# A change to a kernel

A Trainium2 kernel in raw Bass. Each change is traced through the code before it is run; then its result is given, and at the end why.

## The inputs

From the reference program:

~~~python
D_MODEL = 1024
BATCH = 1
SEQ = 256
DEPTH = 2
PLE_DIM = 256
N_MIXERS = 2
D_FF = 2816
FFN_HALF = 0.5
MLA_HEADS = 16
MLA_Q_RANK = 512
MLA_KV_RANK = 256
MLA_NOPE = 64
MLA_ROPE = 32
MLA_V = 64
ROPE_THETA = 10000.0
FOX_HEADS = 16
FOX_HEAD_DIM = 64
Q_BLOCK = 128
EPS = 1e-6
N_MLA_LAYERS = (DEPTH + N_MIXERS - 1) // N_MIXERS
N_FOX_LAYERS = DEPTH // N_MIXERS
DEPTH_2 = 1
BRANCH_W = D_MODEL // 2
POOL_WINDOWS = (2, 4, 8, 16)
N_POOL_GROUPS = len(POOL_WINDOWS)
POOL_GROUP_W = BRANCH_W // N_POOL_GROUPS
DILATED_GROUPS = ((128, 1), (512, 4), (2048, 16))
N_ATT_GROUPS = len(DILATED_GROUPS)
HEAD_DIM = 64
HEADS_PER_GROUP = BRANCH_W // HEAD_DIM
N_ATT_HEADS = N_ATT_GROUPS * HEADS_PER_GROUP
QKV_W = N_ATT_HEADS * HEAD_DIM
NUM_BUCKETS = 32
MAX_DISTANCE = 1024
IN_W = 2 * BRANCH_W + 3 * QKV_W + BRANCH_W + 2 * D_MODEL
RMS_EPS = 1e-6
NEG_INF = -1e30
_drawn_inputs = setup_inputs
def setup_inputs(seed=0):
    out = dict(first_inputs(seed))
    for name, value in second_inputs(seed + 1).items():
        if name != "x":
            out[name + "_2"] = value
    return out
def setup_inputs(seed=0):
    import zlib
    import numpy as np
    out = dict(_drawn_inputs(seed))
    spreads = {}
    factors = {'mla_g_q_lat': 3.292,
     'mla_g_qn': 3.404,
     'mla_g_kn': 3.43,
     'fox_g_qn': 3.068,
     'fox_g_kn': 2.706,
     'norm_gain_2': 3.971,
     'b_gate_2': 28.701,
     'rel_bias_2': 4.641,
     'pool_scale_2': 3.137}
    for name, (base, spread) in spreads.items():
        noise = np.random.default_rng([zlib.crc32(name.encode()), seed]).standard_normal(out[name].shape)
        drawn = base * np.exp(spread * noise) if base else spread * noise
        out[name] = __import__('jax').numpy.asarray(drawn.astype(out[name].dtype))
    for name, factor in factors.items():
        out[name] = (out[name] * factor).astype(out[name].dtype)
    return out
~~~

## The kernel

This version passes the check below. Parts that the changes do not touch are left out, as marked.

~~~python
from contextlib import ExitStack
import numpy as np
import concourse.bass as bass
from concourse import mybir
F32 = mybir.dt.float32
F32R = mybir.dt.float32r
BF16 = mybir.dt.bfloat16
I32 = mybir.dt.int32
ALU = mybir.AluOpType
ACT = mybir.ActivationFunctionType
AX = mybir.AxisListType.X
P = 128
S = 256
NT = S // P
D = 1024
DK = D // P
# ... lines 17 to 19 left out
H = 16
# ... lines 21 to 27 left out
RING = 4
GC = 2048
# ... lines 30 to 49 left out
def plan():
    sizes = {
        "norm": (0, 0, (1, 1, 1, 1), (4, 4, 4, 4)),
# ... lines 53 to 59 stand in the diff
               tuple([n + 2 * (b == 3) for b, n in enumerate(U_FILLS)])),
    }
    order = [("n0", "norm"), ("f0", "ffn_t"), ("n1", "norm"), ("mla", "mla"), ("n2", "norm"),
             ("f1", "ffn_p"), ("n3", "norm"), ("p0", "ple"), ("n4", "norm"), ("f2", "ffn"), ("n5", "norm"),
             ("fox", "fox"), ("n6", "norm"), ("f3", "ffn_p"), ("n7", "norm"), ("p1", "ple"), ("n8", "norm"),
             ("b2", "b2")]
# ... lines 66 to 75 left out
PLAN, NGROUPS = plan()
QUAD = 32
BATCHES = ((0, 3), (3, 6), (6, 9), (9, 11))
BATCH_PART = {3: (0, 0, 5), 4: (0, 5, 10), 5: (0, 10, 16), 6: (1, 0, 5), 7: (1, 5, 10), 8: (1, 10, 16),
# ... lines 80 to 82 left out
    before = {"mla": (1, 1, 1, 0), "fox": (0, 0, 0, 3), "b2": (0, 0, 0, 2)}
    return {n: tuple([a + b for a, b in zip(PLAN[n][x], before[n])] for x in (2, 3)) for n in before}
HEADS = heads_at()
TABLE_AT = (2, 4, 6)
S_FILL = 10
OT_READS = tuple(HEADS["mla"][1][b] + H for b in range(4))
OT_FILLS = tuple(HEADS["mla"][0][b] + (H // 2, H // 2, H, H)[b] for b in range(4))
SHARE_FILLS = (2, 2, 1, 1)
B2_END = tuple(HEADS["b2"][1][b] + U_FILLS[b] + SHARE_FILLS[b] for b in range(4))
PAIRS = H // 2
# ... lines 93 to 103 left out
def build(nc, I, out):
    with ExitStack() as ctx:
        def sem(name):
            return ctx.enter_context(nc.semaphore(name))
# ... lines 108 to 115 left out
        wh = sb("wh", [P, RING, GC], F32R)
        wl = sb("wl", [P, RING, GC], F32R)
        h = sb("h", [P, NT, D])
        hn = sb("hn", [P, NT, D])
        x_at = top[0]
        xh = sb("xh", [P, DK, S], F32R)
        xl = sb("xl", [P, DK, S], F32R)
        ident = sb("ident", [P, P])
# ... lines 124 to 176 left out
        probs = x("probs", [P, 2, 3 * P], offset=o_l + 4 * 1024)
# ... lines 178 to 248 left out
        s_a = hn[:, 0, :].rearrange("p (t n) -> p t n", t=NT)
        s_b = hn[:, 1, :].rearrange("p (t n) -> p t n", t=NT)
        acc_t = ctx.enter_context(nc.psum_tensor("acc", [P, NT, 2, 512], F32))
        M = ctx.enter_context(nc.psum_tensor("misc", [P, 4, 512], F32))
# ... lines 253 to 256 left out
        def acc(q, t):
            return acc_t[:, t, q % 2, :]
        x_in = [sem(f"x_in{t}") for t in range(NT)]
        ident_in = sem("ident_in")
        gains_in = sem("gains_in")
# ... lines 262 to 267 stand in the diff
        piece_hi = sem("piece_hi")
        piece_lo = sem("piece_lo")
        warm_set = sem("warm_set")
        hi_done = sem("hi_done")
        lo_done = sem("lo_done")
        w_used = sem("w_used")
        acc_ready = sem("acc_ready")
        acc_read = [sem(f"acc_read{i}") for i in range(2)]
        m_ready = [sem(f"m_ready{i}") for i in range(4)]
        m_read = [sem(f"m_read{i}") for i in range(4)]
# ... lines 278 to 304 left out
        rin_done = sem("rin_done")
# ... lines 306 to 332 left out
        def acc_reads(q):
            return 2 * (q // 2) + 2
        def tile_ready(eng, q, t, g, i=0, di=0):
            if t == 0 or g is None:
                eng.wait_ge(acc_ready, q + 1 + di * i)
            else:
                eng.wait_ge(w_used, g + 1 + 2 * di * i)
# ... lines 340 to 360 left out
        def _(sp):
# ... lines 362 to 366 left out
            def fetch(g, parts, i=0):
                room(g, i)
                for dst, src in parts:
                    sp.dma_start(dst, src).then_inc(raw_in[g % RING], 16)
            def tall(g, w, row, col, n=512):
                dst = raw[:, g % RING, 0:4 * n].rearrange("p (k n) -> p k n", k=4)
                src = w[row:row + 512, col:col + n].rearrange("(k p) n -> p k n", p=P)
                fetch(g, [(dst[:, 2 * j:2 * j + 2, :], src[:, 2 * j:2 * j + 2, :]) for j in range(2)])
            def wide(g, w, row, col=0):
                dst = raw[:, g % RING, :].rearrange("p (k n) -> p k n", k=2)
                src = w[row:row + 256, col:col + D].rearrange("(k p) n -> p k n", p=P)
                fetch(g, [(dst[:, j:j + 1, :], src[:, j:j + 1, :]) for j in range(2)])
            def gate_up(g, w, k, c, i=0):
                dst = raw[:, g % RING, :].rearrange("p (k u n) -> p k u n", k=4, u=2)
# ... lines 381 to 426 left out
            for n, c in enumerate(FOX_CHUNKS):
                for k in range(2):
                    tall(g + fox_group(n) + k, I["fox_w_in"][0], 512 * k, 512 * c)
                if n == 0:
                    dst = raw[:, (g + 2) % RING, 0:DK * H].rearrange("p (k n) -> p k n", k=DK)
# ... lines 432 to 445 left out
            for n in range(2):
                sp.dma_start(by_position(n), hn[RUN * n:RUN * n + RUN, 0, :]).then_inc(y_out, 16)
            sp.wait_ge(y_done, NT + 1)
            sp.dma_start(by_position(2), hn[0:RUN, 1, :]).then_inc(y_out, 16)
            sp.wait_ge(y_out, 16 * 2 * NT)
        def rows_ready(eng, r, t):
# ... lines 452 to 455 left out
            else:
# ... lines 457 to 459 left out
                eng.wait_ge(acc_read[q % 2], acc_reads(q) - 1 + t)
        def x_cols(x, r, k, t):
            if r == 8:
                x = zh if x is xh else zl
# ... lines 464 to 472 left out
        SMALL = 10
        TURN_AT = {"n1": 4}
# ... lines 475 to 481 stand in the diff
            pe.wait_ge(warm_set, 1)
            for _ in range(9):
                pe.matmul(acc(1, 1), warm[:, 0:P], warm[:, P:P + 512], start=True, stop=True)
            def wait_group(g, i=0):
                pe.wait_ge(lo_done, g - 1 + RING * i)
            def open_acc(q, i=0):
                if q >= 2:
                    pe.wait_ge(acc_read[q % 2], acc_reads(q - 2) + 2 * i)
            def open_tile(q, t):
                if q >= 2:
                    pe.wait_ge(acc_read[q % 2], acc_reads(q - 2) - 1 + t)
            def open_m(b, reads):
                if reads:
                    pe.wait_ge(m_read[b], reads)
            def products(dst, hi, lo, rhs_h, rhs_l, first, last):
# ... lines 497 to 499 left out
            def tall_group(g, q, ah_, al_, k0, kts, n, first, last, x_wait=None):
# ... lines 501 to 512 left out
                mm.then_inc(w_used, 1)
            def wide_tile(g, q, t, ah_, al_, k0, first, last, between=None, x_wait=None):
                s = g % RING
                for k in range(2):
                    if x_wait:
                        x_wait(t, k0 + k)
                    if between and k == 1:
                        between()
                    xa = ah_[:, k0 + k, t * P:(t + 1) * P]
                    xb = al_[:, k0 + k, t * P:(t + 1) * P]
                    st, en = first and k == 0, last and k == 1
                    for n in range(2):
                        r = slice(k * D + n * 512, k * D + (n + 1) * 512)
                        pe.matmul(acc(q + n, t), xa, wh[:, s, r], start=st, stop=False)
                        pe.matmul(acc(q + n, t), xa, wl[:, s, r], start=False, stop=False)
                    for n in range(2):
                        r = slice(k * D + n * 512, k * D + (n + 1) * 512)
                        mm = pe.matmul(acc(q + n, t), xb, wh[:, s, r], start=False, stop=en)
                        if en and t == 0:
                            mm.then_inc(acc_ready, 1)
                if t == NT - 1:
                    mm.then_inc(w_used, 1)
            def wide_first(g, q, ah_, al_):
# ... lines 536 to 544 left out
                mm.then_inc(w_used, 1)
            def wide_stage(g0, q, ah_, al_, kts, k_first=0, x_wait=None, between=None, tiled=False,
# ... lines 547 to 550 left out
                last = kts // 2 - 1
                for t in range(NT):
# ... lines 553 to 555 left out
                    for j in range(last + 1):
                        if t == 0 and j != by_half:
                            wait_group(g0 + j)
                        wide_tile(g0 + j, q, t, ah_, al_, k_first + 2 * j, j == 0, j == last,
                                  between if t and j == last else None, x_wait)
            def turn(b, cols, src, rows=P, m=ident):
                return pe.transpose(M[0:rows, b, cols], src, m[:, :])
# ... lines 563 to 571 left out
            def turn_h(name, r):
                def work():
                    rows_ready(pe, r, 0)
                    turn_rows(name, 0)
                return work
# ... lines 577 to 592 left out
            def first_fill(name, r, g, q, n=512):
                ready = x_wait(name)
                for t in range(NT):
                    open_tile(q, t)
                    for k in range(DK):
# ... lines 598 to 611 left out
                        if t == NT - 1 and k % 4 == 3:
                            mm.then_inc(w_used, 1)
            def ffn(name, nname, r, after, r_after, with_p=None):
# ... lines 615 to 629 left out
                for c in range(FCH):
# ... lines 631 to 647 left out
                    if g0 == 0 and c in TABLE_AT:
                        j = TABLE_AT.index(c)
                        pe.wait_ge(const_ready, 1)
                        open_m(3, r0[3] + j)
# ... lines 652 to 656 left out
            def heads(ready):
                base = HEADS["mla"][1]
                sq = PLAN["mla"][1] + S_FILL
                def turned(i):
                    ready(i)
                    tb, tn = i % 2, i // 2
                    open_m(tb, base[tb] + 2 * tn)
                    for t in range(NT):
                        turn(tb, slice(t * P, (t + 1) * P), qn[:, t, i * DQ:(i + 1) * DQ], DQ)
# ... lines 666 to 678 stand in the diff
                    pe.matmul(sc[:, 2 * P:3 * P], identb[:, :], causal[:, P:2 * P],
                              start=False, stop=True).then_inc(acc_ready, 1)
                def probabilities(j):
                    pe.wait_ge(acc_read[(sq + j) % 2], acc_reads(sq + j))
                    open_m(2, base[2] + j)
                    for n in range(3):
                        mm = turn(2, slice(n * P, (n + 1) * P), probs[:, j % 2, n * P:(n + 1) * P])
                    mm.then_inc(m_ready[2], 1)
                def values(j):
                    pe.wait_ge(m_read[2], base[2] + j + 1)
                    open_m(3, base[3] + j)
                    blocks = [[(0, 0)], [(1, 0), (2, 1)]]
                    for t in range(NT):
                        for n, (col, kt) in enumerate(blocks[t]):
                            mm = pe.matmul(M[:, 3, t * HD:(t + 1) * HD], pT[:, j % 2, col * P:(col + 1) * P],
# ... lines 694 to 704 stand in the diff
                        values(i - 3)
                def begin():
                    turned(0)
                    turned(1)
                    scores(0)
                    turned(2)
                    scores(1)
                    turned(3)
                    scores(2)
                    probabilities(0)
                    turned(4)
                    scores(3)
# ... lines 717 to 719 left out
                    probabilities(2)
                    values(1)
                    scores(4)
# ... lines 723 to 758 stand in the diff
            ffn("f0", "n0", 0, "n1", 1)
            g, q, f, r = PLAN["mla"]
            first_fill("n1", 1, g, q, LAT - QR)
            def turn_latents(ks, fill):
                pe.wait_ge(acc_read[fill % 2], acc_reads(fill))
                for k in ks:
                    if k % 2 == 0:
                        open_m(k // 2, r[k // 2])
                    for t in range(NT):
                        o = (k % 2) * S + t * P
                        mm = turn(k // 2, slice(o, o + P), lat[:, t, k * P:(k + 1) * P])
                    if k % 2:
                        mm.then_inc(m_ready[k // 2], 1)
            open_acc(q + 1)
# ... lines 773 to 782 left out
            def keys_values(c):
# ... lines 784 to 787 left out
                for n in range(2):
                    fill = q + MLA_KV_FILL[c] + n
                    open_acc(fill)
                    for t in range(NT):
# ... lines 792 to 795 left out
                        mm.then_inc(acc_ready if t == 0 else (kv_ready, w_used)[n], 1)
                    if c + n == 0:
                        turn_latents(range(4), q + 1)
            for c in range(2):
                keys_values(c)
                for n in (2 * c, 2 * c + 1):
                    open_acc(q + MLA_Q_FILL[n])
# ... lines 803 to 805 left out
            def mla_ready(i):
                if i % 8 == 0:
                    pe.wait_ge(q_rotated, i // 8 + 1)
                    pe.wait_ge(heads_ready, NT * (i // 8 + 1))
                    fill = q + MLA_KV_FILL[i // 8] + 1
# ... lines 811 to 837 stand in the diff
                fr = PLAN["f1" if name == "p0" else "f3"][3][2]
                ready = x_wait(nname)
                def gate_wait(t, k):
# ... lines 841 to 848 left out
                wide_stage(g, q, xh, xl, DK, 0, gate_wait, None, True, 2)
# ... lines 850 to 852 left out
                for t in range(NT):
                    for n in range(2):
# ... lines 855 to 864 left out
                        mm.then_inc(acc_ready if t == 0 else (proj_ready, w_used)[n], 1)
# ... lines 866 to 869 left out
            def even(i):
                if i < PAIRS:
                    fill = q + fox_fill(1 if i < PAIRS // 2 else 4)
                    if i % (PAIRS // 2) == 0:
                        pe.wait_ge(acc_read[fill % 2], acc_reads(fill))
# ... lines 875 to 880 left out
                if 0 <= j < PAIRS:
                    fill = q + fox_fill(2 if j < PAIRS // 2 else 5)
                    if j % (PAIRS // 2) == 0:
                        pe.wait_ge(acc_read[fill % 2], acc_reads(fill))
# ... lines 885 to 937 left out
            mm.then_inc(w_used, 1)
# ... lines 939 to 1084 left out
            for c in range(len(B2_CHUNKS)):
# ... lines 1086 to 1091 left out
                for k in range(2):
# ... lines 1093 to 1097 left out
                    if w == 1:
# ... lines 1099 to 1101 left out
                        for n in range(NT):
                            dst = M[0:1, 3, n * P:(n + 1) * P].rearrange("p (a t j) -> p a t j", a=2, t=NT)
# ... lines 1104 to 1183 left out
        def _(act):
            act.dma_start(ident[:, :], I["c_mats"][0]).then_inc(ident_in, 16)
            act.dma_start(gains[:, :], I["gains"]).then_inc(gains_in, 16)
            done = [2]
# ... lines 1188 to 1208 left out
            def split_to(n):
                for g in range(done[0], min(n, NGROUPS)):
                    split(g)
                done[0] = max(done[0], min(n, NGROUPS))
# ... lines 1213 to 1258 left out
            def ffn(name, r):
# ... lines 1260 to 1268 left out
                def round_a(c):
                    batch = [n for n, (a, b) in enumerate(BATCHES) if a <= c < b][0]
                    act.wait_ge(turned_done, len(BATCHES) * FIRST_SILU[name] + batch + 1)
                    act.activation(ah[:, 2 * c:2 * c + 2, :], aT[:, 2 * c:2 * c + 2, :], ACT.Copy).then_inc(ah_done, 1)
# ... lines 1273 to 1324 left out
            def square_keys(c):
                act.wait_ge(table_out, 16)
                for t in range(NT):
                    for n in range(2):
                        fill = q + MLA_KV_FILL[c] + n
                        act.wait_ge(acc_read[fill % 2], acc_reads(fill))
                    act.activation(sqb[:, t, 1024 * c:1024 * c + 512].rearrange("p (h d) -> p h d", d=NOPE),
                                   kn4[:, t, 8 * c:8 * c + 8, 0:NOPE], ACT.Square).then_inc(heads_sq, 1)
            def square_queries(c, t):
                w = slice(768 * c, 768 * c + 768)
                q = PLAN["mla"][1]
                for n in (2 * c, 2 * c + 1):
                    fill = q + MLA_Q_FILL[n]
                    act.wait_ge(acc_read[fill % 2], acc_reads(fill))
# ... lines 1339 to 1362 left out
            act.activation(rs[:, 0, 0:1], gains[:, 0:1], ACT.Exp)
            queries(3)
            def heads():
                f, _ = HEADS["mla"]
                sq = PLAN["mla"][1] + S_FILL
                def copy_queries(i):
                    tb, tn = i % 2, i // 2
                    act.wait_ge(m_ready[tb], f[tb] + tn + 1)
                    if i >= 2:
                        act.wait_ge(acc_ready, sq + i - 1)
                    act.activation(qkT[0:DQ, i % 2, 0:S], M[0:DQ, tb, 0:S], ACT.Copy,
                                   scale=headg[0:DQ, 0:1]).then_inc(m_read[tb], 1)
                def exponentials(j):
                    act.wait_ge(max_done, j + 1)
# ... lines 1377 to 1390 stand in the diff
                    exponentials(0)
                    copy_queries(3)
                    exponentials(1)
# ... lines 1394 to 1397 left out
                    exponentials(3)
                    square_queries(1, 1)
                    split_half(0)
# ... lines 1401 to 1419 stand in the diff
            def ple(name, nname, r, after, r_after):
                g, q, _, _ = PLAN[name]
                def sigmoids(t):
# ... lines 1423 to 1445 left out
            def even(i):
                if i < PAIRS:
                    act.wait_ge(m_ready[0], hf[0] + 2 * i + 1)
                    act.activation(qTf[:, :], M[:, 0, 0:S], ACT.Copy, scale=headg[:, 2:3]).then_inc(m_read[0], 1)
                if 0 <= i - 2 < PAIRS:
                    j = i - 2
                    act.wait_ge(m_ready[3], hf[3] + 2 * j + 2)
                    act.activation(of(j), M[:, 3, 0:S], ACT.Copy).then_inc(m_read[3], 1)
            def odd(i):
                if 0 <= i - 2 < PAIRS:
                    j = i - 2
                    act.wait_ge(m_read[2], hr[2] + 2 * j + 2)
                    act.activation(oh[:, j, :], of(j), ACT.Copy).then_inc(oh_done, 1)
                j = i - 1
                if 0 <= j < PAIRS:
                    act.wait_ge(m_ready[3], hf[3] + 2 * j + 1)
                    act.activation(pTf[:, 1, :], M[:, 3, 0:3 * P], ACT.Copy).then_inc(m_read[3], 1)
                if i < PAIRS:
                    for lane in range(2):
                        act.wait_ge(m_read[lane], hr[lane] + 2 * i + 2)
                        for t, (a, b) in enumerate(((0, P), (P, 3 * P))):
                            part = prf[:, i % 2, lane, a:b]
# ... lines 1468 to 1474 left out
            for n, c in enumerate(FOX_CHUNKS):
                w, fill = fox_group(n), q + fox_fill(n)
                for k in range(2 if n else 0):
                    split_to(g + w + k + 3)
                    if n == 1 and k == 0:
# ... lines 1480 to 1482 left out
                        act.activation(fl[:, 1, :, :], fl[:, 1, :, :], ACT.Exp, scale=-1.0).then_inc(forget_exp, 1)
# ... lines 1484 to 1487 left out
                for t in range(NT):
# ... lines 1489 to 1500 left out
                    if n == 0:
                        if t == 0:
                            act.wait_ge(acc_read[q % 2], acc_reads(q - 2))
                        act.activation(qf[:, t, 0:512], acc(q, t), ACT.Copy).then_inc(acc_read[q % 2], 1)
# ... lines 1505 to 1514 left out
            def even(i):
                if i < NU:
                    n = 256 if UNITS[i][0] == 0 else 512
                    act.wait_ge(m_ready[0], hf[0] + 2 * i + 1)
                    act.activation(qT2[:, 0:n], M[:, 0, 0:n], ACT.Copy, scale=HD ** -0.5).then_inc(m_read[0], 1)
                if i:
                    act.wait_ge(m_ready[3], hf[3] + i)
                    act.activation(pT2[:, 1, :], M[:, 3, :], ACT.Copy).then_inc(m_read[3], 1)
# ... lines 1523 to 1540 left out
            def scaledp(t):
                act.wait_ge(m_read[3], HEADS["b2"][1][3])
                return rstdp[:, t:t + 1]
            for c, (what, j) in enumerate(B2_CHUNKS):
                fill = q + B2_FILL[c]
                for k in range(2):
# ... lines 1547 to 1551 left out
                    if w == B2_COMBINE:
                        act.wait_ge(combine_in, 1)
                        act.activation(cmb[:, 2, :], cmb[:, 1, :], ACT.Exp).then_inc(combine_exp, 1)
                    if w == B2_COMBINE + 1:
                        act.wait_ge(shares, 1)
                        part = cmb[:, 1, :].rearrange("p (t g h) -> p t g h", t=NT, g=G3)
# ... lines 1558 to 1561 left out
                    if w == B2_COMBINE + 6:
                        pf = q + B2_YBT
                        for b in range(2):
                            act.wait_ge(acc_read[pf % 2], acc_reads(pf) - 1 + b)
                            act.activation(ybh[:, 2 * b:2 * b + 2, :], yt[:, 2 * b:2 * b + 2, :], ACT.Copy)\
                               .then_inc(oh_done, 1)
                    if k == 1:
                        for t in range(NT):
                            if what in ("q", "v"):
                                tile_ready(act, fill, t, g + w)
                                act.activation(qkv[:, j % 2, 0 if what == "q" else 2, t, :], acc(fill, t),
                                               ACT.Copy, scale=scaledp(t)).then_inc(acc_read[fill % 2], 1)
# ... lines 1574 to 1577 left out
                            elif what == "g":
                                act.wait_ge(acc_read[fill % 2], acc_reads(fill) - 1 + t)
                                part = gts[:, t, 512 * j:512 * j + 512]
                                act.activation(part, part, ACT.Sigmoid).then_inc(gate_done, 1)
# ... lines 1582 to 1590 left out
                if c == 12:
                    pf = q + B2_YAT
                    for k in range(4):
                        act.wait_ge(acc_ready, pf + 1)
                        act.activation(yah[:, k, :], acc(pf, k // 2)[:, (k % 2) * S:(k % 2 + 1) * S], ACT.Copy,
                                       scale=gains[:, G_POOL + k:G_POOL + k + 1]).then_inc(oh_done, 1)
            split_to(g + 39)
            for b in range(4):
# ... lines 1599 to 1602 left out
                act.activation(zh[:, b % 2::2, t * P:(t + 1) * P], M[:, b, :].rearrange("p (k n) -> p k n", k=4),
                               ACT.Copy).then_inc(oh_done, 1)
            squares(9, 0)
            for n in range(2):
                fill, cols = q + B2_OUT + n, slice(512 * n, 512 * n + 512)
                act.wait_ge(acc_read[fill % 2], acc_reads(fill))
# ... lines 1609 to 1611 left out
            act.activation(hn[:, 1, 0:512], hn[:, 1, 0:512], ACT.Copy, scale=scaled(9, 1)).then_inc(y_done, 1)
            act.wait_ge(y_done, NT + 1)
            act.dma_start(by_position(2 * 1 + 1), hn[RUN:2 * RUN, 1, :]).then_inc(y_out, 16)
        @block.vector
        def _(dve):
            done = [2]
# ... lines 1618 to 1622 left out
            def piece(k):
                w = slice(512 * (k % 4), 512 * (k % 4) + 512)
                dve.wait_ge(piece_hi, k + 1)
                dve.tensor_tensor(wl[:, k // 4, w], raw[:, k // 4, w], wh[:, k // 4, w].bitcast(F32), ALU.subtract)\
                   .then_inc(piece_lo, 1)
            def split(g, i=0):
                s, n = g % RING, columns(g)
                dve.wait_ge(hi_done, g - 1 + RING * i)
                dve.tensor_tensor(wl[:, s, 0:n], raw[:, s, 0:n], wh[:, s, 0:n].bitcast(F32), ALU.subtract)\
                   .then_inc(lo_done, 1)
            def split_quarter(n):
                g = done[0]
# ... lines 1635 to 1641 stand in the diff
                g = done[0]
                s, w = g % RING, slice(n * GC // 2, (n + 1) * GC // 2)
                dve.wait_ge(hi_done, g - 1)
                e = dve.tensor_tensor(wl[:, s, w], raw[:, s, w], wh[:, s, w].bitcast(F32), ALU.subtract)
                if n:
                    e.then_inc(lo_done, 1)
                    done[0] += 1
            def split_to(n):
                for g in range(done[0], min(n, NGROUPS)):
                    split(g)
                done[0] = max(done[0], min(n, NGROUPS))
            def split_halves():
                g = done[0]
# ... lines 1655 to 1662 left out
            def rest_x(name, r, t, k, n):
                dve.wait_ge(xh_done, NT * DK * r + n + 1)
                c = NORM_GAIN[r] + k
                dve.scalar_tensor_tensor(x_cols(xl, r, k, t), turned(r, k, t), gains[:, c:c + 1],
                                         x_cols(xh, r, k, t).bitcast(F32),
                                         ALU.mult, ALU.subtract).then_inc(m_read[place(r, k, t)[0]], 1)
# ... lines 1669 to 1723 left out
            def residual(q, g, scale, t):
                for n in range(2):
                    tile_ready(dve, q + n, t, g)
                    part = h[:, t, 512 * n:512 * n + 512]
                    dve.scalar_tensor_tensor(part, acc(q + n, t), scale, part, ALU.mult, ALU.add)\
                       .then_inc(acc_read[(q + n) % 2], 1)
            def next_norm(name, r, q, g, scale, more=1):
# ... lines 1731 to 1741 left out
                for t in range(NT):
                    residual(q, g, scale, t)
                    if t and more == 2:
                        dve.wait_ge(hi_done, done[0] - 1)
# ... lines 1746 to 1750 left out
            def ffn(name, r, after):
# ... lines 1752 to 1765 left out
                def turned_blocks(n):
                    batch, first, last = BATCH_PART[n]
# ... lines 1768 to 1770 left out
                    for m in range(first, last):
                        i, o = m % 4, m // 4
                        src = a_n[QUAD * i:QUAD * i + QUAD, batch % 2, :, 0:256 * (b - a)]
                        dst = aT[QUAD * o:QUAD * o + QUAD, 2 * a:2 * b, :]
# ... lines 1775 to 1805 left out
            dve.memset(hn[:, 1, 0:320], 0.0).then_inc(warm_set, 1)
# ... lines 1807 to 1859 left out
            def keys_values(c, n):
# ... lines 1861 to 1863 left out
                else:
                    dve.wait_ge(w_used, g + MLA_KV[c] + 1)
# ... lines 1866 to 1881 left out
            dve.wait_ge(acc_read[q % 2], acc_reads(q))
# ... lines 1883 to 1896 left out
            def heads():
                f, r = HEADS["mla"]
                sq = PLAN["mla"][1] + S_FILL
                def copy_keys(i):
                    tb, tn = i % 2, i // 2
                    dve.wait_ge(m_ready[tb], f[tb] + tn + 1)
                    if i >= 2:
                        dve.wait_ge(acc_ready, sq + i - 1)
                    dve.wait_ge(m_read[tb], r[tb] + 2 * tn + 1)
                    dve.tensor_scalar(qkT[0:DQ, i % 2, S:2 * S], M[0:DQ, tb, S:2 * S],
# ... lines 1907 to 1913 stand in the diff
                    if j % 8 == 0:
                        dve.wait_ge(heads_rstd, 2 * NT * (j // 8) + 2 * NT)
                    dve.tensor_tensor(nmx[:, :, j], mx, hrs[:, 0:NT, j], ALU.mult).then_inc(max_done, 1)
                def copy_turned(j):
# ... lines 1918 to 1921 left out
                    dve.wait_ge(acc_read[(sq + j) % 2], acc_reads(sq + j))
                    dve.reciprocal(rin[:, :, j:j + 1], rs[:, :, j:j + 1]).then_inc(rin_done, 1)
                def outputs(j):
                    dve.wait_ge(m_ready[3], f[3] + j + 1)
                    dve.wait_ge(rin_done, j + 1)
                    dve.tensor_tensor(hn[:, :, j * HD:(j + 1) * HD],
# ... lines 1928 to 1930 left out
                def step(i):
                    if 0 <= i - 1 < H:
                        maxima(i - 1)
                    if i < H:
                        copy_keys(i)
                    if 0 <= i - 2 < H:
                        copy_turned(i - 2)
                    if 0 <= i - 3 < H:
                        outputs(i - 3)
                def begin():
# ... lines 1941 to 1958 left out
                    sum_queries(1, 0)
                    copy_turned(3)
# ... lines 1961 to 1975 stand in the diff
                residual(q, g + 3, 1.0, 1)
                split_to(done[0] + 1)
                rest(nname, r, 1)
            begin, step = heads()
# ... lines 1980 to 1986 stand in the diff
                elif i == 7:
# ... lines 1988 to 1996 stand in the diff
                g, q, _, _ = PLAN[name]
                def embed(t, n, between=None):
# ... lines 1999 to 2001 left out
                    elif n == 0:
                        dve.wait_ge(proj_ready, 1 if name == "p0" else 2)
                    else:
                        dve.wait_ge(w_used, g + 5)
                    dve.wait_ge(acc_read[(q + n) % 2], acc_reads(q + n))
# ... lines 2007 to 2011 left out
                    dve.wait_ge(acc_read[fill % 2], acc_reads(fill) - 1 + t)
# ... lines 2013 to 2044 left out
            def scale_heads(m):
                n = m + m // 2
                fill = q + fox_fill(n)
                if n == 0:
                    dve.wait_ge(acc_read[fill % 2], acc_reads(fill))
# ... lines 2050 to 2159 left out
            def odd(i):
                if i < NU:
                    grp, n = UNITS[i]
                    for lane in range(2):
# ... lines 2164 to 2166 left out
                        sc, pv = M[:, lane, :], pr2[:, lane, :]
# ... lines 2168 to 2173 left out
                        else:
                            wv = win[:, i % 2, 256 * lane:256 * lane + 256].rearrange("p (m k) -> p m k", m=2)
                            by = "p (m t k) -> p m t k"
                            pv, sc = (v.rearrange(by, m=2, t=NT) for v in (pv, sc))
# ... lines 2178 to 2475 left out
def constants():
# ... lines 2477 to 2494 left out
    for g, w in enumerate(POOL_WINDOWS):
        for t in range(S):
            lo, hi = max(t - w // 2, 0), min(t + w // 2 - 1, S - 1)
# ... lines 2498 to 2522 left out
    feed, I = {}, {}
    for name, a in arrays.items():
        feed[f"in_{name}_dram"] = a
        I[name] = nc.dram_tensor(f"in_{name}_dram", a.shape, mybir.dt.from_np(a.dtype), kind="ExternalInput").ap()
# ... lines 2527 to 2530 left out
~~~

## The check

Each version is built for the chip and then run in the instruction-level simulator with its race detector on. The run must end, and the outputs must be finite and agree with the reference within bounds. A version can fail by a data race, a semaphore race, a deadlock, NaN or inf, wrong values, a read of memory that it has not written, or a refusal by the build. The simulator fills memory that was never written with NaN and refuses most reads of bytes that still belong to an earlier tile.

## Change 1, to the kernel above

~~~diff
--- before.py
+++ after.py
@@ -53,7 +53,7 @@
         "ffn": (33, 13, (0, 0, 0, 0), (0, 0, 0, 0)),
         "ffn_t": (33, 13, (0, 0, 0, G3), (0, 0, 0, G3)),
         "ffn_p": (33, 13, (0, 0, 1, 0), (0, 0, 1, 0)),
-        "mla": (14, 12 + H, (H // 2 + 2, H // 2 + 2, H + 2, H + 1), (H + 2, H + 2, H + 2, H + 1)),
+        "mla": (14, 12 + H, (H // 2 + 2, H // 2 + 2, H + 2, H), (H + 2, H + 2, H + 2, H)),
         "fox": (17, 9, (H, H, H, H + 3), (H, H, H, H + 3)),
         "ple": (5, 4, (0, 0, 0, 0), (0, 0, 0, 0)),
         "b2": (40, 26, tuple([n + 2 * (b == 3) for b, n in enumerate(U_FILLS)]),
@@ -262,6 +262,9 @@
         small_in = sem("small_in")
         ph_done = sem("ph_done")
         oh_done = sem("oh_done")
+        first_hi = sem("first_hi")
+        first_lo = sem("first_lo")
+        quarter_lo = sem("quarter_lo")
         p_in = sem("p_in")
         raw_in = [sem(f"raw_in{i}") for i in range(RING)]
         piece_in = [sem(f"piece_in{i}") for i in range(DK)]
@@ -475,7 +478,7 @@
         FIRST_SILU = {"f0": 0, "f1": 1, "f2": 2, "f3": 3}
         def of(j):
             return hn[:, j // 4, (j % 4) * S:(j % 4 + 1) * S]
-        OH = {"mla": 0, "fox": 4, "b2": 4 + PAIRS}
+        OH = {"mla": 0, "fox": 2, "b2": 2 + PAIRS}
         @block.tensor
         def _(pe):
             warm = hn[:, 1, 0:320].bitcast(BF16)
@@ -666,13 +669,15 @@
                     for t in range(NT):
                         mm = turn(tb, slice(S + t * P, S + (t + 1) * P), kn[:, t, i * DQ:(i + 1) * DQ], DQ)
                     mm.then_inc(m_ready[tb], 1)
-                def scores(j):
+                def scores(j, turn_first=None):
                     tb, tn = j % 2, j // 2
                     pe.wait_ge(m_read[tb], base[tb] + 2 * tn + 2)
                     s = j % 2
                     qT, kT = qkT[0:DQ, s, 0:S], qkT[0:DQ, s, S:2 * S]
                     open_acc(sq + j)
-                    sc = acc(sq + j, 0)
+                    if j >= 5 and j % 2:
+                        turn_first((j - 5) // 2)
+                    sc = acc(sq + j, 1)
                     pe.matmul(sc[:, 0:P], qT[:, 0:P], kT[:, 0:P], start=True, stop=False)
                     pe.matmul(sc[:, 0:P], identb[:, :], causal[:, P:2 * P], start=False, stop=True)
                     pe.matmul(sc[:, P:3 * P], qT[:, P:S], kT, start=True, stop=False)
@@ -694,11 +699,11 @@
                                            vn[:, kt, j * HD:(j + 1) * HD],
                                            start=n == 0, stop=n == len(blocks[t]) - 1)
                     mm.then_inc(m_ready[3], 1)
-                def step(i):
+                def step(i, turn_first):
                     if i < H:
                         turned(i)
                     if 0 <= i - 1 < H:
-                        scores(i - 1)
+                        scores(i - 1, turn_first)
                     if 0 <= i - 2 < H:
                         probabilities(i - 2)
                     if 0 <= i - 3 < H:
@@ -723,36 +728,81 @@
                     probabilities(3)
                     values(2)
                 return begin, step
-            def turn_o(t, k):
-                b, o = 2 * t + k % 2, (k // 2) * P
-                pe.wait_ge(m_read[3], HEADS["mla"][1][3] + 2 * k + 2)
-                open_m(b, OT_READS[b])
-                mm = turn(b, slice(o, o + P), hn[:, t, k * P:(k + 1) * P])
-                if k >= DK - 2:
-                    mm.then_inc(m_ready[b], 1)
             def o_slot(k, n):
                 g = PLAN["mla"][0] + 10 + k // 2
                 return g % RING, slice((k % 2) * D + n * 512, (k % 2) * D + (n + 1) * 512)
-            def o_high(k, first):
-                wait_group(PLAN["mla"][0] + 10 + k // 2)
-                pe.wait_ge(oh_done, OH["mla"] + k % 2 + 1)
+            def o_weights(k, n):
+                quarter = 2 * (k % 2) + n
+                if k < 2 or quarter == 3:
+                    wait_group(PLAN["mla"][0] + 10 + k // 2)
+                else:
+                    pe.wait_ge(quarter_lo, 3 * (k // 2 - 1) + quarter + 1)
+            def turn_first(k):
+                pe.wait_ge(m_read[3], HEADS["mla"][1][3] + 2 * k + 2)
+                if k:
+                    pe.wait_ge(first_lo, k)
+                pe.transpose(acc(PLAN["mla"][1] + S_FILL + 2 * k + 5, 1)[:, 3 * P:4 * P], hn[:, 0, k * P:(k + 1) * P],
+                             ident[:, :])
+            def first_products(k, part):
+                q = PLAN["mla"][1]
+                hi, lo = xh[:, k, 0:P], xl[:, k, 0:P]
+                if part == 0:
+                    pe.wait_ge(first_hi, k + 1)
                 for n in range(2):
                     s, w = o_slot(k, n)
-                    fill = PLAN["mla"][1] + 10 + H + n
-                    if first:
-                        open_tile(fill, 0)
-                    pe.matmul(acc(fill, 0), xh[:, k, 0:P], wh[:, s, w], start=first, stop=False)
-                    pe.matmul(acc(fill, 0), xh[:, k, 0:P], wl[:, s, w], start=False, stop=False)
-            def o_low(k, last):
-                pe.wait_ge(m_read[k % 2], OT_READS[k % 2] + 1)
+                    dst = acc(q + 10 + H + n, 0)
+                    if part == 0:
+                        o_weights(k, n)
+                        if k == 0:
+                            pe.wait_ge(acc_read[(q + 8 + n) % 2], acc_reads(q + 8 + n))
+                        pe.matmul(dst, hi, wh[:, s, w], start=k == 0, stop=False)
+                    if part == n:
+                        pe.matmul(dst, hi, wl[:, s, w], start=False, stop=False)
+                if part == 0:
+                    return
+                if k < DK - 1:
+                    pe.wait_ge(first_lo, k + 1)
+                else:
+                    pe.wait_ge(m_read[2], OT_READS[2] + 1)
                 for n in range(2):
                     s, w = o_slot(k, n)
-                    mm = pe.matmul(acc(PLAN["mla"][1] + 10 + H + n, 0), xl[:, k, 0:P], wh[:, s, w],
-                                   start=False, stop=last)
-                    if last:
+                    mm = pe.matmul(acc(q + 10 + H + n, 0), lo, wh[:, s, w], start=False, stop=k == DK - 1)
+                    if k == DK - 1:
                         mm.then_inc(acc_ready, 1)
-            def o_wait(t, k):
-                pe.wait_ge(m_read[2 * t + k % 2], OT_READS[2 * t + k % 2] + 1)
+            def turn_behind(b, blocks):
+                k = blocks[-1][1]
+                pe.wait_ge(m_read[3], HEADS["mla"][1][3] + 2 * k + 2)
+                open_m(b, OT_READS[b])
+                for n, (t, k) in enumerate(blocks):
+                    mm = turn(b, slice(n * P, n * P + P), hn[:, t, k * P:(k + 1) * P])
+                mm.then_inc(m_ready[b], 1)
+            def second_high(k):
+                fill = PLAN["mla"][1] + 10 + H
+                if k < 6:
+                    pe.wait_ge(oh_done, OH["mla"] + k // 4 + 1)
+                else:
+                    pe.wait_ge(first_hi, k + 1)
+                if k == 0:
+                    pe.wait_ge(first_lo, 6)
+                for n in range(2):
+                    o_weights(k, n)
+                    s, w = o_slot(k, n)
+                    if k == 0:
+                        open_acc(fill + n)
+                    pe.matmul(acc(fill + n, 1), xh[:, k, P:S], wh[:, s, w], start=k == 0, stop=False)
+                    pe.matmul(acc(fill + n, 1), xh[:, k, P:S], wl[:, s, w], start=False, stop=False)
+            def second_low(k):
+                if k == 6:
+                    pe.wait_ge(first_lo, 7)
+                else:
+                    b = 0 if k < 4 else 1 if k < 6 else 2
+                    pe.wait_ge(m_read[b], OT_READS[b] + 1)
+                for n in range(2):
+                    s, w = o_slot(k, n)
+                    mm = pe.matmul(acc(PLAN["mla"][1] + 10 + H + n, 1), xl[:, k, P:S], wh[:, s, w],
+                                   start=False, stop=k == DK - 1)
+                if k % 2:
+                    mm.then_inc(w_used, 1)
             pe.wait_ge(ident_in, 16)
             rows_ready(pe, 0, 0)
             turn_rows("n0", 0)
@@ -811,27 +861,31 @@
                     pe.wait_ge(acc_read[fill % 2], acc_reads(fill))
             begin, step = heads(mla_ready)
             begin()
-            for i in range(6, H + 1):
-                step(i)
-            for k in range(DK - 1):
-                turn_o(0, k)
-            step(H + 1)
-            o_high(0, True)
-            step(H + 2)
-            o_low(0, False)
-            o_high(2, False)
-            o_low(2, False)
-            turn_o(0, DK - 1)
-            for k in range(DK):
-                turn_o(1, k)
-            for k in (4, 6, 1, 3, 5, 7):
-                o_high(k, False)
-                o_low(k, k == DK - 1)
-            open_tile(q + 10 + H, 1)
-            open_tile(q + 11 + H, 1)
-            for j in range(DK // 2):
-                wide_tile(g + 10 + j, q + 10 + H, 1, xh, xl, 2 * j, j == 0, j == DK // 2 - 1,
-                          turn_h("n2", 2) if j == DK // 2 - 1 else None, o_wait)
+            for i in range(6, H + 2):
+                step(i, turn_first)
+                if i > 6:
+                    first_products((i - 7) // 2, (i - 7) % 2)
+                if i == H:
+                    turn_behind(0, [(1, 0), (1, 1), (1, 2), (1, 3)])
+            turn_behind(1, [(1, 4), (1, 5), (0, 6), (1, 6)])
+            second_high(0)
+            step(H + 2, turn_first)
+            first_products(5, 1)
+            second_low(0)
+            second_high(1)
+            second_low(1)
+            turn_behind(2, [(0, 7), (1, 7)])
+            for part in range(2):
+                first_products(6, part)
+            second_high(2)
+            second_low(2)
+            for part in range(2):
+                first_products(7, part)
+            for k in range(3, DK):
+                if k == 6:
+                    turn_h("n2", 2)()
+                second_high(k)
+                second_low(k)
             ffn("f1", "n2", 2, "n3", 3, with_p=0)
             def ple(name, nname, r, after, r_after):
                 g, q, _, _ = PLAN[name]
@@ -1377,14 +1431,16 @@
                     if j >= 2:
                         act.wait_ge(m_ready[2], f[2] + j - 1)
                     for t, (a, b) in enumerate(((0, P), (P, 3 * P))):
-                        act.activation(probs[:, j % 2, a:b], acc(sq + j, 0)[:, a:b], ACT.Exp,
+                        act.activation(probs[:, j % 2, a:b], acc(sq + j, 1)[:, a:b], ACT.Exp,
                                        bias=nmx[:, t, j:j + 1], scale=hrs[:, t, j:j + 1],
                                        accum_out=rs[:, t, j:j + 1]).then_inc(acc_read[(sq + j) % 2], 1)
-                def step(i):
+                def step(i, round_first):
                     if i < H:
                         copy_queries(i)
                     if 0 <= i - 1 < H:
                         exponentials(i - 1)
+                    if i % 2 == 0:
+                        round_first(i // 2 - 3)
                 def begin():
                     for i in range(3):
                         copy_queries(i)
@@ -1401,19 +1457,25 @@
                     exponentials(4)
                     split_half(1)
                 return begin, step
-            def round_rows(fills):
-                for b in range(4):
-                    act.wait_ge(m_ready[b], fills[b] + 1)
-                    t = b // 2
-                    act.activation(xh[:, b % 2::2, t * P:(t + 1) * P], M[:, b, :].rearrange("p (k n) -> p k n", k=4),
-                                   ACT.Copy).then_inc(oh_done, 1)
+            def round_first(k):
+                act.activation(xh[:, k, 0:P], acc(q + S_FILL + 2 * k + 5, 1)[:, 3 * P:4 * P], ACT.Copy)                   .then_inc(first_hi, 1)
+            def round_behind(b):
+                act.wait_ge(m_ready[b], OT_FILLS[b] + 1)
+                if b == 0:
+                    act.activation(xh[:, 0:4, P:S], M[:, 0, :].rearrange("p (k n) -> p k n", k=4), ACT.Copy)                       .then_inc(oh_done, 1)
+                elif b == 1:
+                    act.activation(xh[:, 6, :], M[:, 1, S:2 * S], ACT.Copy).then_inc(first_hi, 1)
+                    act.activation(xh[:, 4:6, P:S], M[:, 1, 0:S].rearrange("p (k n) -> p k n", k=2), ACT.Copy)                       .then_inc(oh_done, 1)
+                else:
+                    act.activation(xh[:, 7, :], M[:, 2, 0:S], ACT.Copy).then_inc(first_hi, 1)
             begin, step = heads()
             begin()
             for i in range(6, H + 1):
-                step(i)
+                step(i, round_first)
                 if i < 10:
                     split_half(i % 2)
-            round_rows(OT_FILLS)
+            for b in range(3):
+                round_behind(b)
             split_to(g + 16)
             norm("n2", 2)
             ffn("f1", 2)
@@ -1635,7 +1697,9 @@
                 s, w = g % RING, slice(n * GC // 4, (n + 1) * GC // 4)
                 dve.wait_ge(hi_done, g - 1)
                 e = dve.tensor_tensor(wl[:, s, w], raw[:, s, w], wh[:, s, w].bitcast(F32), ALU.subtract)
-                if n == 3:
+                if n < 3:
+                    e.then_inc(quarter_lo, 1)
+                else:
                     e.then_inc(lo_done, 1)
                     done[0] += 1
             def split_half(n):
@@ -1907,7 +1971,7 @@
                                       headg[0:DQ, 1:2], None, ALU.mult).then_inc(m_read[tb], 1)
                 def maxima(j):
                     dve.wait_ge(acc_ready, sq + j + 1)
-                    sc = acc(sq + j, 0)
+                    sc = acc(sq + j, 1)
                     mx = mxp[:, j % 2, :]
                     dve.tensor_reduce(mx[:, 0:1], sc[:, 0:P], AX, ALU.max, negate=True)
                     link(dve.tensor_reduce(mx[:, 1:2], sc[:, P:3 * P], AX, ALU.max, negate=True))
@@ -1961,15 +2025,25 @@
                     outputs(2)
                     scale_keys(1, 0)
                 return begin, step
-            def rest_rows(done, banks):
-                for b in banks:
-                    t = b // 2
-                    dve.wait_ge(oh_done, done + b + 1)
-                    dve.tensor_tensor(xl[:, b % 2::2, t * P:(t + 1) * P],
-                                      M[:, b, :].rearrange("p (k n) -> p k n", k=4),
-                                      xh[:, b % 2::2, t * P:(t + 1) * P].bitcast(F32), ALU.subtract)\
-                       .then_inc(m_read[b], 1)
+            def rest_first(k):
+                dve.wait_ge(first_hi, k + 1)
+                dve.tensor_tensor(xl[:, k, 0:P], acc(q + S_FILL + 2 * k + 5, 1)[:, 3 * P:4 * P],
+                                  xh[:, k, 0:P].bitcast(F32), ALU.subtract).then_inc(first_lo, 1)
+            def rest_behind(b):
+                if b == 0:
+                    dve.wait_ge(oh_done, OH["mla"] + 1)
+                    dve.tensor_tensor(xl[:, 0:4, P:S], M[:, 0, :].rearrange("p (k n) -> p k n", k=4),
+                                      xh[:, 0:4, P:S].bitcast(F32), ALU.subtract).then_inc(m_read[0], 1)
+                elif b == 1:
+                    dve.wait_ge(oh_done, OH["mla"] + 2)
+                    dve.tensor_tensor(xl[:, 6, :], M[:, 1, S:2 * S], xh[:, 6, :].bitcast(F32), ALU.subtract)                       .then_inc(first_lo, 1)
+                    dve.tensor_tensor(xl[:, 4:6, P:S], M[:, 1, 0:S].rearrange("p (k n) -> p k n", k=2),
+                                      xh[:, 4:6, P:S].bitcast(F32), ALU.subtract).then_inc(m_read[1], 1)
+                else:
+                    dve.wait_ge(first_hi, DK)
+                    dve.tensor_tensor(xl[:, 7, :], M[:, 2, 0:S], xh[:, 7, :].bitcast(F32), ALU.subtract)                       .then_inc(m_read[2], 1)
             def matrix_out(g, q, r, nname):
+                split_to(g + 5)
                 residual(q, g + 3, 1.0, 0)
                 split_to(g + 6)
                 rest(nname, r, 0)
@@ -1980,7 +2054,7 @@
             begin()
             for i in range(6, H + 3):
                 if i == H + 2:
-                    rest_rows(OH["mla"], range(1))
+                    rest_behind(0)
                 step(i)
                 if i == 6:
                     scale_keys(1, 1)
@@ -1988,9 +2062,11 @@
                     sum_queries(1, 1)
                 elif i >= 8:
                     split_quarter((i - 8) % 4)
-                if i == H + 2:
-                    split_quarter(3)
-            rest_rows(OH["mla"], range(1, 4))
+                if i % 2 == 0 and i <= H:
+                    rest_first(i // 2 - 3)
+            rest_behind(1)
+            split_quarter(3)
+            rest_behind(2)
             matrix_out(g + 10, q + 10 + H, 2, "n2")
             ffn("f1", 2, "n3")
             def ple(name, nname, r, after):
~~~

### Trace

1. Hunks in order.
- `PLAN["mla"]`: bank 3 of `M` loses one fill and one read.
- New semaphores `first_hi`, `first_lo`, `quarter_lo`.
- `OH`: fox 4→2, b2 4+PAIRS→2+PAIRS.
- PE `scores`: scores move to `acc(sq + j, 1)`, with a transpose ahead of them for odd j ≥ 5; `step` passes it through.
- PE `turn_o`/`o_high`/`o_low`/`o_wait` go; `o_weights`, `turn_first`, `first_products`, `turn_behind`, `second_high`, `second_low` come in; the loop is rewritten.
- ACT `exponentials` reads t=1; `round_first`, `round_behind` replace `round_rows`.
- DVE `split_quarter` increments `quarter_lo` for n<3; `maxima` reads t=1; `rest_first`, `rest_behind` replace `rest_rows`; `matrix_out` gains `split_to(g + 5)`.

2. Counts of the `M` banks. Bases are (1,1,1,0). Fills after the heads are 1+8, 1+8, 1+16, 16. One `turn_behind` each on banks 0, 1, 2 gives 10, 10, 18, 16, the new tuple. Reads are 1+16, 1+16, 1+16, 16; `rest_behind` adds one `m_read` each on 0, 1, 2, giving 18, 18, 18, 16. These match. `oh_done` rises at `round_behind(0)` and `(1)` only, so 2 for MLA, as `OH` says.

3. Fill counts on `acc`. `acc_ready` rises once per score and twice at `first_products(7, 1)`, so `residual` at t=0 (`q + n + 1`) is met. `w_used` rises in `second_low` at k=1, 3, 5, 7: four releases for groups g+10..g+13. `residual` at t=1 waits for group g+13, whose release follows the last matmul of both banks.

4. Do the long accumulations collide with scores? `acc(q,t)` is `acc_t[:, t, q % 2, :]`. First products sit in two t=0 banks, scores in two t=1 banks. The opening wait at k=0 is `acc_reads(q + 8 + n)`, the last fills below `S_FILL` = 10. Each t=0 bank gets one `start=k == 0` matmul over all 512 columns and no other start, so no bits are cleared mid-sum.

5. Does the transpose survive the scores? For j=5, k=0 it writes columns 384:512 of the bank; then `start=True` on 0:128 and on 128:384. The Trainium skill's PSUM page says a first matmul clears bits and not data, and unwritten bytes stay readable. ACT and DVE read plain data, so the block is intact.

6. Can a bank be touched by two engines at once? Take j=7, k=1. PE passes `open_acc` (exponentials(5) done) and `first_lo >= 1` (`rest_first(0)` done), then writes. ACT at i=8 runs `exponentials(7)`, which waits for `max_done` 8, itself behind `acc_ready`; `round_first(1)` follows it on ACT. DVE `rest_first(1)` waits `first_hi >= 2`. Last trip j=15, k=5: the bank's next writer is `second_high(0)`, which waits `first_lo >= 6` and `open_acc`. Even scores use the other parity. The chain `first_hi` → `first_lo` closes this.

7. Trips of the producers. PE `turn_first` at i=6, 8, …, 16 gives k=0..5. ACT `i // 2 - 3` at even i gives 0..5. DVE, limited by `i <= H`, gives 0..5. Heads 2k and 2k+1 must be in `hn`: `m_read[3] >= base + 2k + 2`. At i=6 that is `outputs(1)`, long issued; at i=16 it is `outputs(11)`, which DVE issues at i=14. `begin` calls only scores below 5, so the `None` default is not called there.

8. Weights. PE reaches k=0 at i=7, k=2 at i=11, k=5 at i=17. DVE quarters run i=8..11, 12..15, 16..18 plus the last after `rest_behind(1)`. For k=2: `quarter_lo` 1, 2 (i=8, 9). k=3: 3, and `lo_done` (i=11). k=4: 4, 5 (i=12, 13). k=5: 6, `lo_done` (i=14, 15). k=6: 7, 8. k=7: 9, then `lo_done`. This needs the i=8 group to be g+11; `begin` is partly left out. The earlier loop split the same three groups, and its products had to have g+13 before `residual`, while g+14 could not be split until g+10 was released after the loop; so those groups are g+11, g+12 and g+13. Each `quarter_lo` follows a `hi_done` wait, which covers `wh`.

9. Are all products present? Part 0 does hi·wh for both n and hi·wl for n=0; part 1 does hi·wl for n=1 and lo·wh for both. Loop: i=7..17 covers (0,0)…(5,0); (5,1), (6,·), (7,·) follow. Second rows: k=0, 1, 2, then 3..7. Complete.

10. Sources after the loop. Bank 1 packs (1,4), (1,5), (0,6), (1,6): `xh[:, 6, :]` takes S:2S in the order t=0, t=1, and `xh[:, 4:6, P:S]` takes 0:S. Bank 2 packs (0,7), (1,7). `first_hi` reaches 7 then 8; `first_lo` reaches 7. `rest_behind(1)` waits only `oh_done` 2, raised by the later ACT copy; that queue is strict FIFO, so bank 1 is free of ACT too. Each DVE subtract has one PSUM input.

11. Is there a cycle? PE: `turn_behind(1)` needs `outputs(13)` (DVE i=16). `second_high(0)` needs ACT `round_behind(0)`, whose `m_ready[0]` came at i=16. `values(15)` needs `copy_turned(15)` (DVE i=17). DVE i=18 does `rest_behind(0)` first, needing only ACT, then `outputs(15)`. `second_low(0)` follows that. `turn_behind(2)` needs `outputs(15)`. ACT finishes `round_behind(2)` before `split_to(g + 16)`, so waiting there for releases starves nobody.

12. The new `split_to(g + 5)` makes DVE split group g+14 of MLA's base before `residual`. That needs the release of g+10, given at `second_low(1)`. DVE gets there only after `rest_behind(2)`, so PE's last `m_read[2]` wait is already served. `turn_h("n2", 2)` at k=6 needs the t=0 residual; all first products are done by then, and g+10..g+12 are released. The next norm's t=0 writes of `xh`/`xl` use columns 0:P, while the remaining second products read P:S.

13. What else lives in `xh`/`xl` during the heads? They are now written from i=6. `probs` is placed at `o_l + 4 * 1024`; the definitions of `o_l` and the overlays are left out. The earlier version already wrote `xh` while late probabilities could be read, which argues against sharing with `xh`; for `xl` the printed lines do not settle it.

14. Forecast: no printed line fails. The riskiest new access is the transposed block sharing a score bank, closed by `pe.wait_ge(first_lo, k)` and the `first_hi` wait in `rest_first`. The leftover risk is a hidden overlay on `xl`, which could show as a race or as a refused read. A pass is expected.

Verdict before the run: it passes the check (chance of passing: 77 in 100).

### Result

The version passed the check. It also gave the right result on a Trainium2 chip.

## Why change 1 passed

A near version failed with a data race:

~~~text
PsumBankConflict: PSUM bank conflict (core 0): DVE READ(misc) and the earlier PE WRITE(misc) both use PSUM bank 7, partitions 0-31, and nothing orders them: the earlier instruction is PE instruction #1155 and engine DVE is only synchronized with PE instructions through #1154.
Prior Instruction I-1909 :  PE Matmult wait:S[m_read3]>=13 out=[dt.float32@misc_set+1664:[[2048, 128], [1, 128]]] in=[dt.float32@ident_56_set:[[128, 128], [1, 128]], dt.float32@hn_53_set:[[2048, 128], [1, 128]]] start_tensor_calc=True stop_tensor_calc=True is_transpose=True tile_size=(128, 128) tile_position=(0, 0)  update:S[first_ready]++1
[cut]
~~~

From that version to this one (the hunks that bear on the fault; 10 others are left out):

~~~diff
--- before.py
+++ after.py
@@ -480,7 +479,5 @@
         def of(j):
             return hn[:, j // 4, (j % 4) * S:(j % 4 + 1) * S]
-        def first_cols(k):
-            return slice(P + (k % 2) * P, 2 * P + (k % 2) * P)
-        OH = {"mla": 0, "fox": 4, "b2": 4 + PAIRS}
+        OH = {"mla": 0, "fox": 2, "b2": 2 + PAIRS}
         @block.tensor
         def _(pe):
@@ -679,4 +676,6 @@
                     qT, kT = qkT[0:DQ, s, 0:S], qkT[0:DQ, s, S:2 * S]
                     open_acc(sq + j)
+                    if j >= 5 and j % 2:
+                        turn_first((j - 5) // 2)
                     sc = acc(sq + j, 1)
                     pe.matmul(sc[:, 0:P], qT[:, 0:P], kT[:, 0:P], start=True, stop=False)
@@ -741,7 +740,8 @@
             def turn_first(k):
                 pe.wait_ge(m_read[3], HEADS["mla"][1][3] + 2 * k + 2)
-                if k >= 2:
-                    pe.wait_ge(first_lo, k - 1)
-                turn(3, first_cols(k), hn[:, 0, k * P:(k + 1) * P]).then_inc(first_ready, 1)
+                if k:
+                    pe.wait_ge(first_lo, k)
+                pe.transpose(acc(PLAN["mla"][1] + S_FILL + 2 * k + 5, 1)[:, 3 * P:4 * P], hn[:, 0, k * P:(k + 1) * P],
+                             ident[:, :])
             def first_products(k, part):
                 q = PLAN["mla"][1]
@@ -851,20 +862,18 @@
             begin, step = heads(mla_ready)
             begin()
-            turn_first(0)
             for i in range(6, H + 2):
-                step(i)
-                first_products(i // 2 - 3, i % 2)
-                if i % 2:
-                    turn_first((i - 5) // 2)
+                step(i, turn_first)
+                if i > 6:
+                    first_products((i - 7) // 2, (i - 7) % 2)
                 if i == H:
-                    turn_second(range(4))
-            turn_second(range(4, 6))
+                    turn_behind(0, [(1, 0), (1, 1), (1, 2), (1, 3)])
+            turn_behind(1, [(1, 4), (1, 5), (0, 6), (1, 6)])
             second_high(0)
-            step(H + 2)
+            step(H + 2, turn_first)
+            first_products(5, 1)
             second_low(0)
             second_high(1)
             second_low(1)
-            turn_first(7)
-            turn_second(range(6, 8))
+            turn_behind(2, [(0, 7), (1, 7)])
             for part in range(2):
                 first_products(6, part)
@@ -1429,8 +1438,8 @@
                     if i < H:
                         copy_queries(i)
+                    if 0 <= i - 1 < H:
+                        exponentials(i - 1)
                     if i % 2 == 0:
                         round_first(i // 2 - 3)
-                    if 0 <= i - 1 < H:
-                        exponentials(i - 1)
                 def begin():
                     for i in range(3):
@@ -1450,12 +1459,14 @@
                 return begin, step
             def round_first(k):
-                act.wait_ge(first_ready, k + 1)
-                act.activation(xh[:, k, 0:P], M[:, 3, first_cols(k)], ACT.Copy).then_inc(first_hi, 1)
-            def round_second(part):
-                for b in range(2):
-                    act.wait_ge(m_ready[b], OT_FILLS[b] + part + 1)
-                    act.activation(xh[:, 4 * part + b:4 * part + 4:2, P:S],
-                                   M[:, b, S * part:S * part + S].rearrange("p (k n) -> p k n", k=2),
-                                   ACT.Copy).then_inc(oh_done, 1)
+                act.activation(xh[:, k, 0:P], acc(q + S_FILL + 2 * k + 5, 1)[:, 3 * P:4 * P], ACT.Copy)                   .then_inc(first_hi, 1)
+            def round_behind(b):
+                act.wait_ge(m_ready[b], OT_FILLS[b] + 1)
+                if b == 0:
+                    act.activation(xh[:, 0:4, P:S], M[:, 0, :].rearrange("p (k n) -> p k n", k=4), ACT.Copy)                       .then_inc(oh_done, 1)
+                elif b == 1:
+                    act.activation(xh[:, 6, :], M[:, 1, S:2 * S], ACT.Copy).then_inc(first_hi, 1)
+                    act.activation(xh[:, 4:6, P:S], M[:, 1, 0:S].rearrange("p (k n) -> p k n", k=2), ACT.Copy)                       .then_inc(oh_done, 1)
+                else:
+                    act.activation(xh[:, 7, :], M[:, 2, 0:S], ACT.Copy).then_inc(first_hi, 1)
             begin, step = heads()
             begin()
@@ -2019,13 +2028,19 @@
             def rest_first(k):
                 dve.wait_ge(first_hi, k + 1)
-                dve.tensor_tensor(xl[:, k, 0:P], M[:, 3, first_cols(k)], xh[:, k, 0:P].bitcast(F32), ALU.subtract)\
-                   .then_inc(first_lo, 1)
-            def rest_second(part):
-                for b in range(2):
-                    dve.wait_ge(oh_done, OH["mla"] + 2 * part + b + 1)
-                    dve.tensor_tensor(xl[:, 4 * part + b:4 * part + 4:2, P:S],
-                                      M[:, b, S * part:S * part + S].rearrange("p (k n) -> p k n", k=2),
-                                      xh[:, 4 * part + b:4 * part + 4:2, P:S].bitcast(F32), ALU.subtract)\
-                       .then_inc(m_read[b], 1)
+                dve.tensor_tensor(xl[:, k, 0:P], acc(q + S_FILL + 2 * k + 5, 1)[:, 3 * P:4 * P],
+                                  xh[:, k, 0:P].bitcast(F32), ALU.subtract).then_inc(first_lo, 1)
+            def rest_behind(b):
+                if b == 0:
+                    dve.wait_ge(oh_done, OH["mla"] + 1)
+                    dve.tensor_tensor(xl[:, 0:4, P:S], M[:, 0, :].rearrange("p (k n) -> p k n", k=4),
+                                      xh[:, 0:4, P:S].bitcast(F32), ALU.subtract).then_inc(m_read[0], 1)
+                elif b == 1:
+                    dve.wait_ge(oh_done, OH["mla"] + 2)
+                    dve.tensor_tensor(xl[:, 6, :], M[:, 1, S:2 * S], xh[:, 6, :].bitcast(F32), ALU.subtract)                       .then_inc(first_lo, 1)
+                    dve.tensor_tensor(xl[:, 4:6, P:S], M[:, 1, 0:S].rearrange("p (k n) -> p k n", k=2),
+                                      xh[:, 4:6, P:S].bitcast(F32), ALU.subtract).then_inc(m_read[1], 1)
+                else:
+                    dve.wait_ge(first_hi, DK)
+                    dve.tensor_tensor(xl[:, 7, :], M[:, 2, 0:S], xh[:, 7, :].bitcast(F32), ALU.subtract)                       .then_inc(m_read[2], 1)
             def matrix_out(g, q, r, nname):
                 split_to(g + 5)
~~~

The easiest place to break was where each early transpose of `hn` lands. It goes into columns `3 * P:4 * P` of an odd score's bank, between `open_acc(sq + j)` and that score's first matmul. `open_acc` holds PE until `exponentials(j - 2)` has read the bank; `max_done` puts `maxima(j - 2)` before that. `pe.wait_ge(first_lo, k)` covers the previous block's reader. The score's `acc_ready` follows the transpose, so `maxima` and, through `max_done`, `exponentials` and then `round_first` come after it.

The near version used `turn(3, first_cols(k), ...)`, in `M` bank 3, where `values` writes and `outputs` reads. Its message fits k=0: offset 1664 is 3·512+128, and `m_read3>=13` is a base of 11 plus 2, so only `outputs(0)` and `outputs(1)` are awaited. `turn_first(0)` followed `begin()`, which ends in `values(2)`. The cut message does not name the DVE instruction; likely it is `outputs(2)`, ordered after `values(2)` (#1154) but not after the transpose (#1155).

The deciding rule is in the message and the skill's PSUM page: two engines may not use one bank and quadrant unordered, even at disjoint columns. The page calls this a real hardware error; no chip run of the near version is shown.

The trace in hindsight. The forecast was right. Step 6 decided it: it followed the shared score bank through `open_acc`, `first_lo`, `max_done` and `first_hi`, and step 5 showed that the later `start=True` leaves the block's data. Step 8's placing of the i=8 group at g+11 was inferred past left-out lines of `begin`; step 13 left the overlay of `xl` open. The pass settles both for the simulator, and the right result on the chip agrees for that run.

To carry over. When a transpose is moved into a PSUM bank that another stage shares, list every reader of that bank, other columns included, and find the wait that puts each one before the write or after it.
